# A change to a kernel

A Trainium2 kernel in raw Bass for eight cores. Each change is traced through the code before it is run; then its result is given, and at the end why.

## The inputs

From the reference program:

~~~python
D_MODEL = 1024
BATCH = 8
SEQ = 2048
DEPTH = 1
DEC_BATCH = 32
DEC_SEQ = 16
S5_GROUP = 16
S5_GROUPS = 32
S5_WIDTH = S5_GROUP * S5_GROUPS
S5_STATE = 64
LRU_WIDTH = D_MODEL
LRU_HEADS = 16
LRU_HEAD_DIM = LRU_WIDTH // LRU_HEADS
LRU_C = 8.0
CONV_W = 4
IN_COLS = 2 * S5_WIDTH + 2 * LRU_WIDTH + 2 * D_MODEL
EPS = 1e-6
DT_MIN = 1e-3
DT_MAX = 1e-1
def setup_inputs(seed: int = 0) -> dict:
    key = jax.random.key(seed)
    ks = jax.random.split(key, 32)
    f = jnp.float32
    nrm = lambda k, s, sc: sc * jax.random.normal(k, s, f)
    x_prompt = nrm(ks[0], (BATCH, SEQ, D_MODEL), 1.0)
    x_sample = nrm(ks[1], (DEC_BATCH, DEC_SEQ, D_MODEL), 1.0)
    state_s5 = nrm(ks[2], (DEPTH, DEC_BATCH, S5_GROUPS, S5_STATE, 2), 0.3)
    state_lru = nrm(ks[3], (DEPTH, DEC_BATCH, LRU_WIDTH), 0.5)
    state_conv = nrm(ks[4], (DEPTH, DEC_BATCH, CONV_W - 1, LRU_WIDTH), 1.0)
    ln_gain = 1.0 + nrm(ks[5], (DEPTH, D_MODEL), 0.05)
    w_in = nrm(ks[6], (DEPTH, D_MODEL, IN_COLS), D_MODEL ** -0.5)
    s5_lambda_re = -0.5 * jnp.exp(nrm(ks[7], (DEPTH, S5_GROUPS, S5_STATE), 0.05))
    s5_lambda_im = (math.pi * jnp.arange(S5_STATE, dtype=f)[None, None, :]
                    + nrm(ks[8], (DEPTH, S5_GROUPS, S5_STATE), 0.02))
    s5_log_dt = jax.random.uniform(ks[9], (DEPTH, S5_GROUPS), f,
                                   math.log(DT_MIN), math.log(DT_MAX))
    s5_b_re = nrm(ks[10], (DEPTH, S5_GROUPS, S5_STATE, S5_GROUP), (2.0 * S5_GROUP) ** -0.5)
    s5_b_im = nrm(ks[11], (DEPTH, S5_GROUPS, S5_STATE, S5_GROUP), (2.0 * S5_GROUP) ** -0.5)
    s5_c_re = nrm(ks[12], (DEPTH, S5_GROUPS, S5_GROUP, S5_STATE), S5_STATE ** -0.5)
    s5_c_im = nrm(ks[13], (DEPTH, S5_GROUPS, S5_GROUP, S5_STATE), S5_STATE ** -0.5)
    s5_d = nrm(ks[14], (DEPTH, S5_GROUPS, S5_GROUP), 1.0)
    w_glu = nrm(ks[15], (DEPTH, S5_WIDTH, S5_WIDTH), S5_WIDTH ** -0.5)
    b_glu = nrm(ks[16], (DEPTH, S5_WIDTH), 0.01)
    conv_w = nrm(ks[17], (DEPTH, CONV_W, LRU_WIDTH), CONV_W ** -0.5)
    conv_b = nrm(ks[18], (DEPTH, LRU_WIDTH), 0.01)
    lru_wa = nrm(ks[19], (DEPTH, LRU_HEADS, LRU_HEAD_DIM, LRU_HEAD_DIM), LRU_HEAD_DIM ** -0.5)
    lru_ba = nrm(ks[20], (DEPTH, LRU_HEADS, LRU_HEAD_DIM), 0.01)
    lru_wx = nrm(ks[21], (DEPTH, LRU_HEADS, LRU_HEAD_DIM, LRU_HEAD_DIM), LRU_HEAD_DIM ** -0.5)
    lru_bx = nrm(ks[22], (DEPTH, LRU_HEADS, LRU_HEAD_DIM), 0.01)
    a_c = jax.random.uniform(ks[23], (DEPTH, LRU_WIDTH), f, 0.9, 0.999)
    a_base = a_c ** (1.0 / LRU_C)
    lru_lambda = jnp.log(a_base) - jnp.log1p(-a_base)
    w_pa = nrm(ks[24], (DEPTH, S5_WIDTH, D_MODEL), S5_WIDTH ** -0.5)
    w_pb = nrm(ks[25], (DEPTH, LRU_WIDTH, D_MODEL), LRU_WIDTH ** -0.5)
    w_out = nrm(ks[26], (DEPTH, D_MODEL, D_MODEL), D_MODEL ** -0.5)
    final_gain = 1.0 + nrm(ks[27], (D_MODEL,), 0.05)
    return {'x_prompt': x_prompt, 'x_sample': x_sample, 'state_s5': state_s5,
            'state_lru': state_lru, 'state_conv': state_conv, 'ln_gain': ln_gain,
            'w_in': w_in, 's5_lambda_re': s5_lambda_re, 's5_lambda_im': s5_lambda_im,
            's5_log_dt': s5_log_dt, 's5_b_re': s5_b_re, 's5_b_im': s5_b_im,
            's5_c_re': s5_c_re, 's5_c_im': s5_c_im, 's5_d': s5_d, 'w_glu': w_glu,
            'b_glu': b_glu, 'conv_w': conv_w, 'conv_b': conv_b, 'lru_wa': lru_wa,
            'lru_ba': lru_ba, 'lru_wx': lru_wx, 'lru_bx': lru_bx, 'lru_lambda': lru_lambda,
            'w_pa': w_pa, 'w_pb': w_pb, 'w_out': w_out, 'final_gain': final_gain}
~~~

## The kernel

This version passes the check below. Parts that the changes do not touch are left out, as marked.

~~~python
import numpy as np
import concourse.bass as bass
import concourse.mybir as mybir
from concourse.bass_utils import run_bass_kernel_spmd
F32 = mybir.dt.float32
BF16 = mybir.dt.bfloat16
I32 = mybir.dt.int32
AF = mybir.ActivationFunctionType
ALU = mybir.AluOpType
NCORES = 8
D = 1024
NTOK = 2048 + 64
NT, HB, NU = 704, 352, 3
NC = NT // 8
NPC = 80
NBLK, NPAIR = 17, 9
RING, AHEAD = 8, 6
NXR = 12
PAD, GB = 4, 358
# ... lines 20 to 26 stand in the diff
        self.ap = ap
        self.off = off
    def take(self, shape, dt=F32):
        n = int(np.prod(shape[1:]))
        words = (n + 1) // 2 if dt == BF16 else n
        assert self.off + words <= self.ap.shape[1], (self.off, words, self.ap.shape)
        v = self.ap[:, self.off:self.off + words]
        self.off += words
        if dt != F32:
            v = v.bitcast(dt)
        if len(shape) == 3:
            v = v.rearrange("p (a b) -> p a b", b=shape[2])
        elif len(shape) == 4:
            v = v.rearrange("p (a b c) -> p a b c", b=shape[2], c=shape[3])
        return v
class Chain:
    def __init__(self, eng, sem):
        self.eng, self.sem, self.n, self.prior = eng, sem, 0, None
    def ready(self):
        if self.prior is not None:
            self.eng.wait_ge(*self.prior)
        return self.eng
    def put(self, ins, sem=None):
        if sem is None:
            self.n += 1
            ins.then_inc(self.sem, 1)
            self.prior = (self.sem, self.n)
        else:
# ... lines 55 to 105 stand in the diff
            yield "ub", j, 0
        if j > 0:
# ... lines 108 to 136 left out
def zbs(a, b):
    for n in range(a, b):
        yield "zb", n // 3, n % 3
FRONT = ("norm", "ua", "za", "zb", "ub", "merge", "out")
COLS = {"ua": 0, "za": 4, "ub": 8, "zb": 16, "ga": 24, "gb": 32, "pa": 40, "pb": 48}
def tables():
    front, side, ring = {}, {}, []
    nf = ns = 0
    for stage, k, u in plan():
        if stage in FRONT:
            front[stage, k, u] = nf
            nf += 1
        names = {"merge": ["gb", "pa", "pb"]}.get(stage, [stage])
# ... lines 150 to 156 stand in the diff
    return front, side, ring
def build_program():
    nc = bass.Bass("TRN2", target_bir_lowering=False)
    def din(name, shape, dt=F32):
        return nc.dram_tensor(name, list(shape), dt, kind="ExternalInput").ap()
# ... lines 162 to 165 left out
    def sb(name, shape, dt=F32):
        return nc.alloc_sbuf_tensor(name, list(shape), dt).ap()
    def sem(name):
        return nc.alloc_semaphore(name)
    x_all = din("x_all", [NTOK, D])
    w_in_h = din("w_in_h", [40, 128, 1024])
    w_glu_h = din("w_glu_h", [128, 4, 512])
# ... lines 173 to 177 left out
    fvec_h = din("fvec_h", [128, NFV])
    ln_h = din("ln_h", [128, D])
    fg_h = din("fg_h", [128, D])
# ... lines 181 to 189 stand in the diff
    st_halo_h = din("st_halo_h", [128, 8, 5, 3])
    st_s5_h = din("st_s5_h", [128, 2, 16, 5])
# ... lines 192 to 198 left out
    ybz_w = sb("ybz_w", [128, 8448])
    gz_w = sb("gz_w", [128, 4224])
    ring = [sb(f"ring{i}", [128, 1024], BF16) for i in range(RING)]
    wab_w = sb("wab_w", [128, 1024])
# ... lines 203 to 209 stand in the diff
    hst = sb("hst", [128, 8, 5])
    halo = sb("halo", [128, 8, 5, 3])
# ... lines 212 to 218 stand in the diff
    sza = gz_w.bitcast(BF16).rearrange("p (j t) -> p j t", j=4)
    wa_bd = wab_w[:, 0:512].bitcast(BF16).rearrange("p (a b) -> p a b", b=128)
    wx_bd = wab_w[:, 512:1024].bitcast(BF16).rearrange("p (a b) -> p a b", b=128)
    w_glu = glu_w.bitcast(BF16).rearrange("p (a b) -> p a b", b=512)
# ... lines 223 to 233 stand in the diff
    sga = [R[:, off:off + 1056].bitcast(BF16) for off in [4224 + 1056 * k for k in range(4)] + [1056 * k for k in range(4)]]
    A = Arena(R, T_off)
# ... lines 236 to 238 left out
    A = Arena(R, T_off)
# ... lines 240 to 243 left out
    xr = [A.take([128, D]) for _ in range(3)]
    fg = A.take([128, D])
# ... lines 246 to 280 stand in the diff
    cvec = A.take([128, NC])
# ... lines 282 to 287 stand in the diff
    def bc_last(ap2, n):
        return ap2.unsqueeze(2).broadcast_to([128, ap2.shape[1], n])
    def bc_mid(ap2, n):
        return ap2.unsqueeze(1).broadcast_to([128, n, ap2.shape[1]])
    def grp(ap4, two, gi):
        return ap4[two * 64:two * 64 + 64, gi, :, :].rearrange("p a b -> p (a b)")
# ... lines 294 to 297 left out
    def ss(key):
        return slot[2 + side[key] % 2]
# ... lines 300 to 315 left out
    def gated(key, u):
# ... lines 317 to 326 stand in the diff
    s_f, s_s = sem("f"), sem("s")
    s_wd = [sem(f"wd{i}") for i in range(RING)]
    s_ua, s_za, s_zb, s_ga = (sem(n) for n in ("uad", "zad", "zbd", "gad"))
    s_du = [sem(f"du{u}") for u in range(NU)]
    s_u8 = [sem(f"u8{u}") for u in range(NU)]
    s_dy = [sem(f"dy{u}") for u in range(NU)]
    s_ya = [sem(f"ya{u}") for u in range(NU)]
    s_zd, s_z1, s_v, s_spf, s_sp, s_ge, s_gsg, s_gtm, s_yg = (
        sem(n) for n in ("zd", "z1", "v", "spf", "spd", "ge", "gsgd", "gtmd", "yg"))
    s_ub, s_hp, s_cv, s_xcb, s_xcm, s_r, s_i, s_a2, s_a, s_q, s_g1, s_gg, s_gap, s_scan, s_yb, s_hst = (
        sem(n) for n in ("ubd", "hp", "cv", "xcbd", "xcmd", "r", "i", "a2d", "a", "q", "g1", "ggd", "gapd", "scan", "ybd", "hstd"))
# ... lines 338 to 341 left out
    fdone, sdone = [], []
    for stage, k, u in plan():
# ... lines 344 to 359 left out
        elif stage == "out":
            fdone.append((s_ra, k + 1))
# ... lines 362 to 368 stand in the diff
            sdone += [(s_ge, 4 * u + 2 * k + q + 1) for q in range(2)]
# ... lines 370 to 373 left out
    def sp(e):
# ... lines 375 to 377 left out
        def xload(b):
            n, r0 = rows_of(b)
# ... lines 380 to 402 stand in the diff
                    if b < NBLK:
                        xload(b)
            elif stage == "shin":
# ... lines 406 to 414 stand in the diff
            elif stage == "shout":
                e.wait_ge(s_ge, 4 * u + 4)
                e.dma_start(out=d_y[u], in_=U8[u].rearrange("p a i c -> p a (i c)")).then_inc(s_dy[u], 16)
# ... lines 418 to 449 left out
    def pe(e):
# ... lines 451 to 455 left out
        def bank_cd(key):
            s = side[key]
            if s >= 2:
                e.wait_ge(*sdone[s - 2])
            return ss(key)
# ... lines 461 to 473 left out
        e.wait_ge(s_vset, 1)
        for stage, k, u in plan():
            key = (stage, k, u)
            n3 = 3 * k + u
            if stage == "norm":
                psv = bank_ab(key).bitcast(BF16).rearrange("p (b k t) -> p b k t", b=2, t=128)
                for b in range(2 * k, min(2 * k + 2, NBLK)):
# ... lines 481 to 487 stand in the diff
                    e.wait_ge(s_hT, 3 * u + 3)
                win(stage, k, u, bank_ab(key)).then_inc(s_f, 1)
            elif stage == "ga":
                win(stage, k, u, bank_cd((stage, k, u, 0))).then_inc(s_s, 1)
            elif stage == "ub":
                if n3 == 0:
                    e.wait_ge(s_pad, 1)
# ... lines 495 to 501 left out
                if u == 2:
                    for kk in range(8):
# ... lines 504 to 523 stand in the diff
                    e.wait_ge(s_u8[u], 128)
                if u == 0:
                    e.wait_ge(s_bce, 2 * k + 2)
                for q in range(2):
                    psv = bank_cd((stage, k, u, q)).rearrange("p (b x) -> p b x", b=2)[:, :, 0:HB].rearrange("p b (g r c) -> p b g r c", g=2, r=2)
                    for gl in range(4):
                        gp = 8 * k + 4 * q + gl
                        for w in range(2):
                            g = 2 * gp + w
                            for r in range(2):
                                m = e.matmul(psv[64 * w:64 * w + 64, gl // 2, gl % 2, r, :], lhsT=BcT[:, gp, r, 64 * w:64 * w + 64],
                                             rhs=U8[u][:, g % 8, g // 8, :], start=True, stop=True)
# ... lines 536 to 554 stand in the diff
                    e.wait_ge(s_glw, 16)
# ... lines 556 to 599 left out
            elif stage == "out":
# ... lines 601 to 605 left out
                for h in range(2):
                    for kk in range(8):
# ... lines 608 to 619 stand in the diff
        def squares(k):
            for b in range(2 * k, min(2 * k + 2, NBLK)):
                m, _ = rows_of(b)
                st = statA[0:m, b % 4, :]
                e.wait_ge(s_xl[b % 4], 16 * (b // 4 + 1))
                if b >= 4:
                    e.wait_ge(s_f, front["norm", b // 2 - 2, (b // 2 - 2) // 3] + 1)
                    e.wait_ge(s_xb, b - 3)
                e.activation(out=xsb[b % 4][0:m, :], in_=xt[b % 4][0:m, :], func=AF.Square, accum_out=st[:, 0:1]).then_inc(s_sq, 1)
                e.wait_ge(s_sq, b + 1)
                e.activation(out=st[:, 1:2], in_=st[:, 0:1], func=AF.Sqrt, bias=1e-6, scale=1.0 / D).then_inc(s_sd, 1)
        squares(0)
        for stage, k, u in plan():
# ... lines 633 to 635 left out
                e.wait_ge(s_f, front[key] + 1)
# ... lines 637 to 646 stand in the diff
                if k < NPAIR - 1:
                    e.copy(out=hT[:, :, r0:r0 + 256].rearrange("p k (b t) -> p b k t", b=2), in_=psv).then_inc(s_hT, 1)
                else:
# ... lines 650 to 674 stand in the diff
                    psv = ss((stage, k, u, q)).rearrange("p (b x) -> p b x", b=2)[:, :, 0:HB].rearrange("p b (g c) -> p b g c", g=4)
                    e.activation(out=U8[u][:, :, 2 * k + q, :].rearrange("p (g w) c -> p w g c", w=2), in_=psv, func=AF.Gelu_apprx_tanh).then_inc(s_ge, 1)
            elif stage == "glu":
                for q in range(4):
                    e.wait_ge(s_s, side[stage, k, u, q] + 1)
                    g = halves(ss((stage, k, u, q)))
                    e.activation(out=g, in_=g, func=AF.Tanh, bias=hv[:, 24 + q:25 + q], scale=0.5).then_inc(s_gsg, 1)
# ... lines 682 to 749 left out
    def dve(e):
        c = Chain(e, s_vs)
        def tt(out, a, b, op, to=None):
            c.put(c.ready().tensor_tensor(out=out, in0=a, in1=b, op=op), to)
        def ts(out, a, s1, op0, s2=None, op1=None):
            if op1 is None:
                c.put(c.ready().tensor_scalar(out=out, in0=a, scalar1=s1, scalar2=None, op0=op0))
            else:
                c.put(c.ready().tensor_scalar(out=out, in0=a, scalar1=s1, scalar2=s2, op0=op0, op1=op1))
        def cp(out, a):
            c.put(c.ready().tensor_copy(out=out, in_=a))
        def norm(b):
            n, _ = rows_of(b)
            st = statA[0:n, b % 4, :]
            if b == 0:
                e.wait_ge(s_ln, 16)
            e.wait_ge(s_sd, b + 1)
# ... lines 767 to 790 stand in the diff
        ts(angt, angt, 1.0 / TWO_PI, ALU.mult)
        tt(KA, bc_last(are, NK), bc_mid(kvec, 16), ALU.mult, to=s_ka)
        tt(KG, bc_last(angt, NK), bc_mid(kvec, 16), ALU.mult)
# ... lines 794 to 843 stand in the diff
        tt(zv, zv, xv, ALU.mult)
# ... lines 845 to 851 left out
        c.put(c.ready().scalar_tensor_tensor(out=pv, in0=pv, scalar=2.0, in1=yv, op0=ALU.mult, op1=ALU.add))
        ts(clam, pv, -8.0, ALU.mult)
        ts(hv[:, 0:8], fvec[:, FV_BA:FV_BA + 8], 0.5, ALU.mult)
# ... lines 855 to 912 stand in the diff
                    e.memset(R8T[:, :, 80:88:2], 0.0).then_inc(s_vs, 1)
                    e.wait_ge(s_vs, c.n + 3)
                nf = 1 if u < 2 else 5
                for q in range(2):
                    sl = slice(4 * q, 4 * q + 4)
                    psv = ss((stage, k, u, q)).rearrange("p (b x) -> p b x", b=2)[:, :, 0:HB].rearrange("p b (g r c) -> p b g r c", g=2, r=2)
                    four = lambda ap: ap[:, sl, :].rearrange("p (b g) c -> p b g c", b=2)
                    e.wait_ge(s_s, side[stage, k, u, q] + 1)
# ... lines 921 to 1062 left out
    def pool(e):
        src = {"ua": 0, "za": 4, "ub": 8, "zb": 16, "ga": 24, "gb": 32}
        def load(n):
            name, k = wl[n]
            if n >= RING:
# ... lines 1068 to 1070 left out
                else:
                    if was == "ga":
                        e.wait_ge(s_s, side[was, kw, 2, 0] + 1)
                    else:
                        e.wait_ge(s_f, front["merge" if was == "gb" else was, kw, 2] + 1)
            if name == "pa":
                e.dma_start(out=ring[n % RING][:, 0:512], in_=w_pa_h[k]).then_inc(s_wd[n % RING], 16)
            elif name == "pb":
# ... lines 1079 to 1119 stand in the diff
                n8 = place[stage, k] + AHEAD
                if RING <= n8 < len(wl):
                    load(n8)
            elif stage == "merge" and u == 2:
                for name in ("gb", "pa", "pb"):
                    n8 = place[name, k] + AHEAD
# ... lines 1126 to 1132 stand in the diff
                e.wait_ge(s_scan, k)
                e.tensor_copy(out=hst[:, k - 1, 0:1], in_=rb[(k - 1) % 2][:, 2047:2048])
                e.tensor_copy(out=hst[:, k - 1, 1:5], in_=gaps(rb[(k - 1) % 2])[:, :, 18]).then_inc(s_hst, 1)
            elif stage == "merge" and u == 2 and 3 <= k:
                if k == 3:
                    e.wait_ge(s_ma, 12)
                    for kk in range(8):
                        e.dma_start(out=w_out[:, kk, :], in_=w_out_h[:, kk, :]).then_inc(s_wo, 16)
# ... lines 1141 to 1155 left out
def _shared_layout(inp):
# ... lines 1157 to 1193 left out
    logdt = np.broadcast_to(g("s5_log_dt")[0][:, None], (32, 64))
    d["s5prm_h"] = np.ascontiguousarray(np.stack([gp_layout(lam_re), gp_layout(lam_im), gp_layout(np.ascontiguousarray(logdt))], axis=1))
# ... lines 1196 to 1207 stand in the diff
def _state_layout(inp, core):
    f = np.float32
# ... lines 1210 to 1236 left out
    R = res.results
# ... lines 1238 to 1255 left out
~~~

## The check

Each version is built for the chip and then run in the instruction-level simulator with its race detector on. The run must end, and the outputs must be finite and agree with the reference within bounds. A version can fail by a data race, a semaphore race, a deadlock, NaN or inf, wrong values, a read of memory that it has not written, or a refusal by the build. The simulator fills memory that was never written with NaN and refuses most reads of bytes that still belong to an earlier tile.

## Change 1, to the kernel above

~~~diff
--- before.py
+++ after.py
@@ -20,7 +20,7 @@
 NG = 2 * NT + 2 * GB
 NCP = NC
 TWO_PI = float(2 * np.pi)
-KZ, KI, KC, K1, K8, NK = 0, 8, 16, 24, 25, 26
+KZ, KC, K1, K8, NK = 0, 8, 8, 15, 16
 FV_CW, FV_CB, FV_BA, FV_BX, FV_LAM, FV_BG, FV_LNG, NFV = 0, 32, 40, 48, 56, 64, 68, 76
 class Arena:
     def __init__(self, ap, off=0):
@@ -55,51 +55,59 @@
             ins.then_inc(sem, 1)
             self.prior = (sem, 1)
 def plan():
-    for u in range(NU):
-        for p in range(3 * u, 3 * u + 3):
-            if p == 4:
-                yield "bct", 1, 0
-            if p == 7:
-                yield "bct", 3, 0
-            yield "norm", p, u
-        for i in range(4):
-            yield "ua", i, u
-        yield "shin", 0, u
-        if u < 2:
-            yield "bct", 2 * u, 0
-        if u > 0:
-            yield "toep", u - 1, 0
+    for p in range(3):
+        yield "norm", p, 0
+    yield "ua", 0, 0
+    yield "ua", 1, 0
+    yield "norm", 3, 1
+    yield "ua", 2, 0
+    yield "ua", 3, 0
+    yield "shin", 0, 0
+    yield "za", 0, 0
+    yield "za", 1, 0
+    yield "norm", 4, 1
+    yield "za", 2, 0
+    yield "za", 3, 0
+    yield "norm", 5, 1
+    for i in range(4):
+        yield "ua", i, 1
+    yield "shin", 0, 1
+    yield "norm", 6, 2
+    yield "norm", 7, 2
+    for q in range(4):
+        yield "bct", q, 0
+    yield "kv", 0, 0
     yield "z", 0, 0
+    for q in range(4):
+        yield "toep", q, 0
+    yield "norm", 8, 2
     for i in range(4):
-        yield "za", i, 0
-    yield "toep", 2, 0
+        yield "za", i, 1
     yield "z", 1, 0
-    yield "za", 0, 1
-    yield "za", 1, 1
-    yield "toep", 3, 0
+    for i in range(4):
+        yield "ua", i, 2
+    yield "shin", 0, 2
     yield "y", 0, 0
-    yield "z", 0, 1
-    for i in (2, 3):
-        yield "za", i, 1
     for i in range(4):
         yield "za", i, 2
+    yield "z", 0, 1
     yield "y", 1, 0
     yield "shout", 0, 0
+    yield from zbs(0, 6)
     yield "z", 1, 1
-    yield from zbs(0, 5)
     yield "y", 0, 1
+    yield from zbs(6, 10)
+    yield "glu", 0, 0
     yield "z", 0, 2
-    yield from zbs(5, 10)
     yield "y", 1, 1
     yield "shout", 0, 1
-    yield "glu", 0, 0
+    yield from zbs(10, 15)
     yield "z", 1, 2
-    yield from zbs(10, 15)
     yield "y", 0, 2
     yield from zbs(15, 20)
+    yield "glu", 0, 1
     yield "y", 1, 2
     yield "shout", 0, 2
-    yield "glu", 0, 1
     yield from zbs(20, 24)
     for j in range(9):
         if j < 8:
@@ -150,7 +158,7 @@
         for name in names:
             if name in COLS and (name, k) not in ring:
                 ring.append((name, k))
-        parts = {"bct": 1, "toep": 1, "z": 2, "y": 2, "glu": 4, "gate": 2, "ga": 1, "merge": 2}.get(stage, 0)
+        parts = {"bct": 1, "kv": 1, "toep": 1, "z": 2, "y": 2, "glu": 4, "gate": 2, "ga": 1, "merge": 2}.get(stage, 0)
         for q in range(parts):
             side[stage, k, u, q] = ns
             ns += 1
@@ -181,9 +189,8 @@
     s5prm_h = din("s5prm_h", [128, 3, 16])
     s5b_h = din("s5b_h", [128, 2, 16, 16])
     s5c_h = din("s5c_h", [128, 2, 16, 16])
-    dvec_h = din("dvec_h", [128, 32])
+    dmask_h = din("dmask_h", [128, 512])
     ident_h = din("ident_h", [128, 128])
-    tmask_h = din("tmask_h", [128, 128])
     kvec_h = din("kvec_h", [128, NK])
     cvec_h = din("cvec_h", [128, NC])
     st_h_h = din("st_h_h", [128, 8, 5])
@@ -203,7 +210,7 @@
     glu_w = sb("glu_w", [128, 1024])
     fvec = sb("fvec", [128, NFV])
     ident = sb("ident", [128, 128])
-    identb = sb("identb", [128, 128], BF16)
+    identp = sb("identp", [128, 240], BF16)
     clam = sb("clam", [128, 8])
     hv = sb("hv", [128, 32])
     R8 = sb("R8", [128, 16])
@@ -212,7 +219,7 @@
     s5st = sb("s5st", [128, 2, 16, 5])
     statA = sb("statA", [128, 4, 4])
     statB = sb("statB", [128, NXR, 4])
-    small = sb("small", [128, 400])
+    small = sb("small", [128, 364])
     R = sb("R", [128, 24512])
     slot = [nc.alloc_psum_tensor(f"slot{i}", [128, 1024], F32).ap() for i in range(4)]
     szb = ybz_w.bitcast(BF16).rearrange("p (j t) -> p j t", j=8)
@@ -223,11 +230,13 @@
     A = Arena(R)
     ua = [A.take([128, 8, 4, NC], BF16) for _ in range(NU)]
     U8 = [A.take([128, 8, 4, NC], BF16) for _ in range(NU)]
+    U8 = [U8[2], U8[0], U8[1]]
     T_off = A.off
     ZR, ZI, WR, WI, S1, S2 = (A.take([128, 8, NC]) for _ in range(6))
     Sp = [[A.take([128, 8, NC], BF16) for _ in range(2)] for _ in range(2)]
     T_end = A.off
     CC, CS, R8T = (A.take([128, 16, NC]) for _ in range(3))
+    K_off = A.off
     Toep = A.take([128, 32, 128], BF16)
     BcT = A.take([128, 16, 2, 128], BF16)
     Cc2 = A.take([128, 16, 2, 128], BF16)
@@ -246,35 +255,26 @@
     xr += [glu_w, wab_w] + [R[:, 1056 * k:1056 * k + D] for k in range(3)] + [gz_w[:, D * k:D * k + D] for k in range(4)]
     w_out = R[:, 4224:4224 + 4096].bitcast(BF16).rearrange("p (a b) -> p a b", b=1024)
     junkB = ybz_w[:, 0:512].bitcast(BF16)
-    xt = [gz_w[:, 1024 * i:1024 * i + 1024] for i in range(4)]
-    A = Arena(ybz_w)
-    xsb = [A.take([128, D], BF16) for _ in range(4)]
-    ln = A.take([128, D])
-    Gz = [[A.take([128, 4, 8, 16], BF16) for _ in range(2)], [A.take([128, 4, 8, 16], BF16)]]
-    Gz[1].append(Arena(wab_w, 672).take([128, 4, 8, 16], BF16))
-    TA2, TB2 = A.take([128, 4, 8, 16]), Arena(glu_w).take([128, 4, 8, 16])
-    Gi = [[A.take([128, 4, 8, 16]) for _ in range(2)] for _ in range(2)]
-    Cc = [[A.take([128, 4, 8, 16]) for _ in range(2)] for _ in range(2)]
+    xt = [R[:, 2816 + 1024 * i:2816 + 1024 * i + 1024] for i in range(4)]
+    ln = wab_w
     b2 = glu_w[:, 0:512].rearrange("p (r a b) -> p r a b", r=2, b=16)
     c2 = glu_w[:, 512:1024].rearrange("p (r a b) -> p r a b", r=2, b=16)
-    T1 = wab_w[:, 0:512].rearrange("p (a b) -> p a b", b=128)
-    tmask = wab_w[:, 512:640]
-    dvec = wab_w[:, 640:672]
-    U2 = R[:, 4224 + 2816:4224 + 4224]
-    A = Arena(U2)
+    A = Arena(ybz_w, 4224)
+    xsb = [A.take([128, D], BF16) for _ in range(4)]
+    TA, TB = (A.take([128, 8, 8, 16]) for _ in range(2))
+    Kv = TA.rearrange("p a b c -> p (a b c)")[:, 0:256].bitcast(BF16)
+    A = Arena(R[:, T_off:T_end])
+    Gz = [A.take([128, 16, 8, 16]) for _ in range(2)]
     PWre, PWim = (A.take([128, 16, NK]) for _ in range(2))
     Bre, Bim = (A.take([128, 16, 16]) for _ in range(2))
-    A = Arena(R[:, 2816:4224])
-    TA, TB = (A.take([128, 4, 8, 16]) for _ in range(2))
-    A = Arena(R[:, T_off:T_end])
+    dmask = A.take([128, 512])
+    A = Arena(R[:, K_off:])
     KA, KG, MAG = (A.take([128, 16, NK]) for _ in range(3))
     pNI = A.take([128, 16, NK], I32)
     pNF, pHS, PC, PS_, FRK = (A.take([128, 16, NK]) for _ in range(5))
     tb = A.take([128, 16, 16])
-    A = Arena(R[:, T_off:T_end])
-    CHT, FRC = (A.take([128, 16, NC]) for _ in range(2))
-    cNI = A.take([128, 16, NC], I32)
-    cHS = CC
+    CHT = A.take([128, 16, NC])
+    cNI, FRC, cHS = CS.bitcast(I32), CC, CC
     A = Arena(small)
     prm = A.take([128, 3, 16])
     kvec = A.take([128, NK])
@@ -282,6 +282,7 @@
     dt_, are, angt, nr, t1, t2, den, cre, cim, FRK8 = (A.take([128, 16]) for _ in range(10))
     yv, av, xv, zv, z2, pv = (A.take([128, 8]) for _ in range(6))
     lam_re, lam_im, logdt = prm[:, 0, :], prm[:, 1, :], prm[:, 2, :]
+    ncim = sb("ncim", [128, 16, 16])
     tmpR, tmpI = small[:, 0:40].rearrange("p (a b) -> p a b", b=5), small[:, 40:80].rearrange("p (a b) -> p a b", b=5)
     front, side, wl = tables()
     place = {key: n for n, key in enumerate(wl)}
@@ -317,10 +318,10 @@
         return ss(key).rearrange("p (b x) -> p b x", b=2)[:, :, 0:wide(u)]
     s_par, s_ln, s_small, s_mid = (sem(n) for n in ("par", "lnl", "smalls", "mid"))
     s_glw, s_wab = sem("glw"), sem("wab")
-    s_vs, s_dt, s_ka, s_mag, s_fr, s_hs, s_ch, s_hs2, s_av, s_xv = (
-        sem(n) for n in ("vs", "dt", "ka", "mag", "fr", "hs", "ch", "hs2", "avd", "xvd"))
-    s_pw, s_gz, s_bc, s_bce, s_pf, s_gi, s_cc, s_c2, s_tp, s_tm, s_te = (
-        sem(n) for n in ("pw", "gz", "bc", "bce", "pf", "gid", "ccd", "c2d", "tp", "tm", "te"))
+    s_vs, s_dt, s_ka, s_mag, s_fr, s_hs, s_ch, s_hs2, s_av, s_xv, s_r8 = (
+        sem(n) for n in ("vs", "dt", "ka", "mag", "fr", "hs", "ch", "hs2", "avd", "xvd", "r8d"))
+    s_pw, s_gz, s_bce, s_c2, s_nc, s_kv, s_te = (
+        sem(n) for n in ("pw", "gz", "bce", "c2d", "ncd", "kvd", "te"))
     s_vset = sem("vset")
     s_xl = [sem(f"xl{i}") for i in range(4)]
     s_sq, s_sd, s_rcp, s_xb, s_hT, s_pad = (sem(n) for n in ("sq", "sd", "rcp", "xb", "hTd", "pad"))
@@ -362,7 +363,9 @@
         elif stage == "bct":
             sdone.append((s_bce, k + 1))
         elif stage == "toep":
-            sdone.append((s_tm, k + 1))
+            sdone.append((s_te, 2 * k + 2))
+        elif stage == "kv":
+            sdone.append((s_kv, 2))
         elif stage == "z":
             sdone += [(s_zd, 2 * (2 * u + k) + q + 1) for q in range(2)]
         elif stage == "y":
@@ -380,23 +383,11 @@
             if b >= 4:
                 e.wait_ge(s_xb, b - 3)
             e.dma_start(out=xt[b % 4][0:n, :], in_=x_all[r0:r0 + n, :]).then_inc(s_xl[b % 4], 16)
-        e.dma_start(out=prm, in_=s5prm_h).then_inc(s_par, 16)
-        e.dma_start(out=kvec, in_=kvec_h).then_inc(s_par, 16)
-        e.dma_start(out=cvec, in_=cvec_h).then_inc(s_par, 16)
         xload(0)
+        e.dma_start(out=ln, in_=ln_h).then_inc(s_ln, 16)
         xload(1)
-        e.dma_start(out=b2, in_=s5b_h).then_inc(s_small, 16)
-        e.dma_start(out=c2, in_=s5c_h).then_inc(s_small, 16)
-        e.dma_start(out=ident, in_=ident_h).then_inc(s_small, 16)
-        e.dma_start(out=fvec, in_=fvec_h).then_inc(s_small, 16)
-        e.dma_start(out=ln, in_=ln_h).then_inc(s_ln, 16)
         xload(2)
         xload(3)
-        e.dma_start(out=tmask, in_=tmask_h).then_inc(s_mid, 16)
-        e.dma_start(out=dvec, in_=dvec_h).then_inc(s_mid, 16)
-        e.dma_start(out=hst, in_=st_h_h).then_inc(s_mid, 16)
-        e.dma_start(out=halo, in_=st_halo_h).then_inc(s_mid, 16)
-        e.dma_start(out=s5st, in_=st_s5_h).then_inc(s_mid, 16)
         for stage, k, u in plan():
             if stage == "norm":
                 for b in (2 * k + 4, 2 * k + 5):
@@ -406,9 +397,8 @@
                 e.wait_ge(s_ua, 4 * u + 4)
                 e.dma_start(out=d_u[u], in_=ua[u].rearrange("p t i c -> p t (i c)")).then_inc(s_du[u], 16)
                 e.wait_ge(s_du[u], 16)
-                if u == 2:
-                    e.wait_ge(s_gz, 8)
-                    e.wait_ge(s_cc, 8)
+                if u > 0:
+                    e.wait_ge(s_xb, NBLK)
                 for t in range(8):
                     e.dma_start(out=U8[u][16 * t:16 * t + 16].rearrange("p a i c -> p a (i c)"),
                                 in_=d_u[u].rearrange("(g h) t x -> t h g x", g=8)[t]).then_inc(s_u8[u], 16)
@@ -481,7 +471,7 @@
                     n, _ = rows_of(b)
                     e.wait_ge(s_xb, b + 1)
                     for kk in range(8):
-                        m = e.transpose(out=psv[:, b % 2, kk, 0:n], in_=xsb[b % 4][0:n, kk * 128:(kk + 1) * 128], identity=identb[0:n, 0:n])
+                        m = e.transpose(out=psv[:, b % 2, kk, 0:n], in_=xsb[b % 4][0:n, kk * 128:(kk + 1) * 128], identity=identp[0:n, 0:n])
                 m.then_inc(s_f, 1)
             elif stage in ("ua", "za", "zb"):
                 if stage == "ua" and k == 0:
@@ -504,20 +494,28 @@
                         m = e.matmul(sample_v(key)[:, :, 3:19], lhsT=w[:, kk, :], rhs=hT[:, kk, PAD + 2048:PAD + NTOK].rearrange("p (s l) -> p s l", l=16), start=kk == 0, stop=kk == 7)
                 m.then_inc(s_f, 1)
             elif stage == "bct":
-                psv = bank_cd((stage, k, u, 0))[:, 0:512].bitcast(BF16).rearrange("p (g r x) -> p g r x", g=4, r=2)
-                e.wait_ge(s_gz, 2 * k + 2)
+                psv = bank_cd((stage, k, u, 0)).rearrange("p (g r x) -> p g r x", g=4, r=2)
+                e.wait_ge(s_gz, k // 2 + 1)
                 for gi in range(4):
                     for r in range(2):
-                        m = e.transpose(out=psv[:, gi, r, :], in_=Gz[k % 2][r][:, gi, :, :].rearrange("p a b -> p (a b)"), identity=identb)
+                        m = e.transpose(out=psv[:, gi, r, :], in_=Gz[r][:, 4 * k + gi, :, :].rearrange("p a b -> p (a b)"), identity=ident)
+                m.then_inc(s_s, 1)
+            elif stage == "kv":
+                psv = bank_cd((stage, k, u, 0)).rearrange("p (w x) -> p w x", w=2)
+                e.wait_ge(s_nc, 1)
+                for gp in range(16):
+                    for w in range(2):
+                        h = slice(64 * w, 64 * w + 64)
+                        o = psv[:, w, 16 * gp:16 * gp + 16]
+                        e.matmul(o, lhsT=Gz[0][h, gp, :, :].rearrange("p a b -> p (a b)"), rhs=c2[h, 0, gp, :], start=True, stop=False)
+                        m = e.matmul(o, lhsT=Gz[1][h, gp, :, :].rearrange("p a b -> p (a b)"), rhs=ncim[h, gp, :], start=False, stop=True)
                 m.then_inc(s_s, 1)
             elif stage == "toep":
-                psv = bank_cd((stage, k, u, 0)).rearrange("p (w g x) -> p w g x", w=2, g=4)
-                e.wait_ge(s_gi, 2 * k + 2)
-                e.wait_ge(s_cc, 2 * k + 2)
-                for w in range(2):
-                    for gi in range(4):
-                        e.matmul(psv[:, w, gi, :], lhsT=grp(Gi[k % 2][0], w, gi), rhs=grp(Cc[k % 2][0], w, gi), start=True, stop=False)
-                        m = e.matmul(psv[:, w, gi, :], lhsT=grp(Gi[k % 2][1], w, gi), rhs=grp(Cc[k % 2][1], w, gi), start=False, stop=True)
+                out = bank_cd((stage, k, u, 0))
+                e.wait_ge(s_kv, 2)
+                for h in range(2):
+                    lag = 16 * (7 - 2 * k - h)
+                    m = e.matmul(out[:, 512 * h:512 * h + 512], lhsT=identp[:, lag:lag + 128], rhs=Kv, start=True, stop=True)
                 m.then_inc(s_s, 1)
             elif stage == "z":
                 if k == 0:
@@ -536,19 +534,21 @@
                     m.then_inc(s_s, 1)
             elif stage == "y":
                 if u == 0:
-                    e.wait_ge(s_te, 2 * k + 2)
-                    e.wait_ge(s_c2, 4 * k + 4)
+                    e.wait_ge(s_te, 8)
+                    e.wait_ge(s_c2, 4)
                 e.wait_ge(s_sp, 2 * u + k + 1)
                 for q in range(2):
                     psv = bank_cd((stage, k, u, q)).rearrange("p (b x) -> p b x", b=2)[:, :, 0:HB].rearrange("p b (g c) -> p b g c", g=4)
                     i = 2 * k + q
-                    for gl in range(4):
-                        for w in range(2):
-                            g = 8 * i + 2 * gl + w
-                            gp, h = 4 * i + gl, slice(64 * w, 64 * w + 64)
-                            e.matmul(psv[:, w, gl, :], lhsT=Toep[:, g, :], rhs=U8[u][:, g % 8, g // 8, :], start=True, stop=False)
-                            e.matmul(psv[:, w, gl, :], lhsT=Cc2[h, gp, 0, :], rhs=Sp[k][0][h, 4 * q + gl, :], start=False, stop=False)
-                            m = e.matmul(psv[:, w, gl, :], lhsT=Cc2[h, gp, 1, :], rhs=Sp[k][1][h, 4 * q + gl, :], start=False, stop=True)
+                    for term in range(3):
+                        for gl in range(4):
+                            for w in range(2):
+                                g = 8 * i + 2 * gl + w
+                                gp, h = 4 * i + gl, slice(64 * w, 64 * w + 64)
+                                if term == 0:
+                                    m = e.matmul(psv[:, w, gl, :], lhsT=Toep[:, 16 * w + gp, :], rhs=U8[u][:, g % 8, g // 8, :], start=True, stop=False)
+                                else:
+                                    m = e.matmul(psv[:, w, gl, :], lhsT=Cc2[h, gp, term - 1, :], rhs=Sp[k][term - 1][h, 4 * q + gl, :], start=False, stop=term == 2)
                     m.then_inc(s_s, 1)
             elif stage == "glu":
                 if u == 0:
@@ -608,12 +608,21 @@
                         m = e.matmul(out[0:n, 512 * h:512 * h + 512], lhsT=mT[:, kk, r0:r0 + n], rhs=w_out[:, kk, 512 * h:512 * h + 512], start=kk == 0, stop=kk == 7)
                 m.then_inc(s_f, 1)
     def act(e):
-        e.wait_ge(s_par, 48)
+        e.dma_start(out=prm, in_=s5prm_h).then_inc(s_par, 16)
+        e.dma_start(out=kvec, in_=kvec_h).then_inc(s_par, 16)
+        e.dma_start(out=fvec, in_=fvec_h).then_inc(s_small, 16)
+        e.dma_start(out=b2, in_=s5b_h).then_inc(s_small, 16)
+        e.dma_start(out=ident, in_=ident_h).then_inc(s_small, 16)
+        e.dma_start(out=cvec, in_=cvec_h).then_inc(s_mid, 16)
+        e.dma_start(out=c2, in_=s5c_h).then_inc(s_mid, 16)
+        e.dma_start(out=dmask, in_=dmask_h).then_inc(s_mid, 16)
+        e.dma_start(out=hst, in_=st_h_h).then_inc(s_mid, 16)
+        e.dma_start(out=halo, in_=st_halo_h).then_inc(s_mid, 16)
+        e.dma_start(out=s5st, in_=st_s5_h).then_inc(s_mid, 16)
+        e.wait_ge(s_par, 32)
         e.activation(out=dt_, in_=logdt, func=AF.Exp).then_inc(s_dt, 1)
         e.wait_ge(s_ka, 1)
         e.activation(out=MAG, in_=KA, func=AF.Exp).then_inc(s_mag, 1)
-        e.wait_ge(s_av, 1)
-        e.activation(out=xv, in_=av, func=AF.Exp, scale=-1.0).then_inc(s_xv, 1)
         e.wait_ge(s_fr, 1)
         e.activation(out=PS_, in_=FRK, func=AF.Sin, scale=TWO_PI).then_inc(s_hs, 1)
         e.activation(out=pHS, in_=FRK, func=AF.Sin, scale=TWO_PI / 2).then_inc(s_hs, 1)
@@ -637,10 +646,22 @@
             if stage == "norm":
                 if k + 1 < NPAIR:
                     squares(k + 1)
-                if k == 3:
+                if k == 4:
                     e.wait_ge(s_ch, 1)
                     e.activation(out=CS, in_=FRC, func=AF.Sin, scale=TWO_PI).then_inc(s_hs2, 1)
+                    e.wait_ge(s_hs2, 1)
                     e.activation(out=cHS, in_=FRC, func=AF.Sin, scale=TWO_PI / 2).then_inc(s_hs2, 1)
+                    e.wait_ge(s_hs2, 2)
+                    e.activation(out=cHS, in_=cHS, func=AF.Square).then_inc(s_hs2, 1)
+                    e.wait_ge(s_hs2, 3)
+                    e.activation(out=CC, in_=cHS, func=AF.Identity, scale=-2.0, bias=1.0).then_inc(s_hs2, 1)
+                    e.wait_ge(s_r8, 1)
+                    e.copy(out=R8T[:, :, 1:NC], in_=bc_last(R8, NC - 1)).then_inc(s_hs2, 1)
+                    e.wait_ge(s_mid, 96)
+                    e.activation(out=ncim, in_=c2[:, 1, :, :], func=AF.Identity, scale=-1.0).then_inc(s_nc, 1)
+                if k == 8:
+                    e.wait_ge(s_av, 1)
+                    e.activation(out=xv, in_=av, func=AF.Exp, scale=-1.0).then_inc(s_xv, 1)
                 e.wait_ge(s_f, front[key] + 1)
                 r0 = PAD + 256 * k
                 psv = fs(key).bitcast(BF16).rearrange("p (b k t) -> p b k t", b=2, t=128)
@@ -650,25 +671,24 @@
                     e.copy(out=hT[:, :, r0:r0 + 64], in_=psv[:, 0, :, 0:64]).then_inc(s_hT, 1)
             elif stage == "ua":
                 if u == 2:
-                    e.wait_ge(s_gz, 8)
+                    e.wait_ge(s_xb, NBLK)
                 e.copy(out=ua[u][:, :, k, :].rearrange("p t (b c) -> p b t c", b=2),
                        in_=halves(fs(key)).rearrange("p b (c t) -> p b t c", t=8)).then_inc(s_ua, 1)
             elif stage == "za":
                 e.activation(out=unit(sza[:, k, :], u).rearrange("p (t b c) -> p b t c", t=8, b=2),
                              in_=halves(fs(key)).rearrange("p b (c t) -> p b t c", t=8), func=AF.Silu).then_inc(s_za, 1)
             elif stage == "zb":
-                if n == 0:
-                    e.wait_ge(s_te, 4)
-                    e.wait_ge(s_cc, 8)
+                if n == 12:
+                    e.wait_ge(s_s, side["toep", 3, 0, 0] + 1)
                 e.activation(out=two(unit(szb[:, k, :], u)), in_=halves(fs(key)), func=AF.Silu).then_inc(s_zb, 1)
             elif stage == "bct":
                 e.wait_ge(s_s, side[stage, k, u, 0] + 1)
-                e.copy(out=BcT[:, 4 * k:4 * k + 4, :, :].rearrange("p a r x -> p (a r x)"),
-                       in_=ss((stage, k, u, 0))[:, 0:512].bitcast(BF16)).then_inc(s_bce, 1)
+                e.copy(out=BcT[:, 4 * k:4 * k + 4, :, :].rearrange("p a r x -> p (a r x)"), in_=ss((stage, k, u, 0))).then_inc(s_bce, 1)
             elif stage == "toep":
-                e.wait_ge(s_cc, 2 * k + 2)
-                for r in range(2):
-                    e.copy(out=Cc2[:, 4 * k:4 * k + 4, r, :], in_=Cc[k % 2][r].rearrange("p g a b -> p g (a b)")).then_inc(s_c2, 1)
+                e.wait_ge(s_s, side[stage, k, u, 0] + 1)
+                for h in range(2):
+                    t = 2 * k + h
+                    e.copy(out=Toep[:, :, 16 * t:16 * t + 16], in_=ss((stage, k, u, 0))[:, 512 * h:512 * h + 512].rearrange("p (g x) -> p g x", x=16)).then_inc(s_te, 1)
             elif stage == "y":
                 for q in range(2):
                     e.wait_ge(s_s, side[stage, k, u, q] + 1)
@@ -767,24 +787,22 @@
             e.reciprocal(out=st[:, 2:3], in_=st[:, 1:2]).then_inc(s_rcp, 1)
             e.wait_ge(s_rcp, b + 1)
             e.scalar_tensor_tensor(out=xsb[b % 4][0:n, :], in0=xt[b % 4][0:n, :], scalar=st[:, 2:3], in1=ln[0:n, :], op0=ALU.mult, op1=ALU.mult).then_inc(s_xb, 1)
-        def gz(q):
+        def family(half, k0, Xre, Xim):
+            G = slice(8 * half, 8 * half + 8)
             def pw(p):
-                return p[:, 4 * q:4 * q + 4, KZ:KZ + 8].unsqueeze(3).broadcast_to([128, 4, 8, 16])
+                return p[:, G, k0:k0 + 8].unsqueeze(3).broadcast_to([128, 8, 8, 16])
             def bb(x):
-                return x[:, 4 * q:4 * q + 4, :].unsqueeze(2).broadcast_to([128, 4, 8, 16])
-            if q >= 2:
-                e.wait_ge(s_s, side["bct", q - 2, 0, 0] + 1)
-            tt(TA, pw(PWre), bb(Bre), ALU.mult)
-            tt(TB, pw(PWim), bb(Bim), ALU.mult)
-            c.put(c.ready().tensor_tensor(out=Gz[q % 2][0], in0=TA, in1=TB, op=ALU.subtract), None)
-            c.ready().wait_ge(s_vs, c.n)
-            tt(TA, pw(PWre), bb(Bim), ALU.mult)
-            tt(TB, pw(PWim), bb(Bre), ALU.mult)
-            c.ready().tensor_tensor(out=Gz[q % 2][1], in0=TA, in1=TB, op=ALU.add).then_inc(s_gz, 1)
-            e.wait_ge(s_gz, 2 * q + 1)
-            e.tensor_copy(out=nr[:, 0:1], in_=nr[:, 1:2]).then_inc(s_gz, 1)
-            c.prior = (s_gz, 2 * q + 2)
+                return x[:, G, :].unsqueeze(2).broadcast_to([128, 8, 8, 16])
+            tt(TA, pw(PWre), bb(Xre), ALU.mult)
+            tt(TB, pw(PWim), bb(Xim), ALU.mult)
+            yield G
+            tt(TA, pw(PWre), bb(Xim), ALU.mult)
+            tt(TB, pw(PWim), bb(Xre), ALU.mult)
+            yield G
+        flat = lambda ap: ap.rearrange("p a b c -> p a (b c)")
         e.memset(hT[:, :, 0:PAD], 0.0).then_inc(s_pad, 1)
+        e.memset(identp[:, 128:240], 0.0).then_inc(s_pad, 1)
+        e.memset(R8T[:, :, 0:1], 0.0).then_inc(s_pad, 1)
         e.wait_ge(s_dt, 1)
         tt(are, lam_re, dt_, ALU.mult)
         tt(angt, lam_im, dt_, ALU.mult)
@@ -794,50 +812,79 @@
         cp(pNI, KG)
         cp(pNF, pNI)
         tt(FRK, KG, pNF, ALU.subtract, to=s_fr)
-        e.wait_ge(s_small, 64)
-        lamv = fvec[:, FV_LAM:FV_LAM + 8]
-        ts(yv, lamv, -1.0, ALU.mult)
-        tt(av, yv, lamv, ALU.max, to=s_av)
-        c.put(c.ready().tensor_copy(out=identb, in_=ident), s_vset)
+        e.wait_ge(s_small, 48)
+        c.put(c.ready().tensor_copy(out=identp[:, 0:128], in_=ident), s_vset)
         cp(FRK8, FRK[:, :, K8])
         tt(nr, lam_re, lam_re, ALU.mult)
         tt(t2, lam_im, lam_im, ALU.mult)
         tt(den, nr, t2, ALU.add)
         c.put(c.ready().reciprocal(out=den, in_=den))
+        norm(0)
         e.wait_ge(s_mag, 1)
-        cp(R8, MAG[:, :, K8])
+        c.put(c.ready().tensor_copy(out=R8, in_=MAG[:, :, K8]), s_r8)
         e.wait_ge(s_hs, 2)
         tt(PWim, MAG, PS_, ALU.mult)
         tt(pHS, pHS, pHS, ALU.mult)
         ts(PC, pHS, -2.0, ALU.mult, 1.0, ALU.add)
         tt(PWre, MAG, PC, ALU.mult)
+        norm(1)
         lbim = PWim[:, :, K1]
         ts(nr, PWre[:, :, K1], -1.0, ALU.add)
         tt(t1, nr, lam_re, ALU.mult)
         tt(t2, lbim, lam_im, ALU.mult)
         tt(t1, t1, t2, ALU.add)
+        norm(2)
         tt(cre, t1, den, ALU.mult)
         tt(t1, lbim, lam_re, ALU.mult)
         tt(t2, nr, lam_im, ALU.mult)
         tt(t1, t1, t2, ALU.subtract)
         tt(cim, t1, den, ALU.mult)
+        norm(3)
         bre, bim = b2[:, 0, :, :], b2[:, 1, :, :]
         tt(Bre, bc_last(cre, 16), bre, ALU.mult)
         tt(tb, bc_last(cim, 16), bim, ALU.mult)
         tt(Bre, Bre, tb, ALU.subtract)
+        norm(4)
         tt(Bim, bc_last(cre, 16), bim, ALU.mult)
         tt(tb, bc_last(cim, 16), bre, ALU.mult)
-        tt(Bim, Bim, tb, ALU.add, to=s_pw)
-        norm(0)
-        norm(1)
+        tt(Bim, Bim, tb, ALU.add)
+        norm(5)
+        e.wait_ge(s_mid, 96)
         tt(CHT, bc_last(FRK8, NC), bc_mid(cvec, 16), ALU.mult)
+        norm(6)
         cp(cNI, CHT)
         cp(FRC, cNI)
-        norm(2)
+        norm(7)
         tt(FRC, CHT, FRC, ALU.subtract, to=s_ch)
-        norm(3)
-        norm(4)
-        norm(5)
+        for half in range(2):
+            norm(8 + 4 * half)
+            for r, G in enumerate(family(half, KZ, Bre, Bim)):
+                m = c.ready().tensor_tensor(out=flat(Gz[r][:, G]), in0=flat(TA), in1=flat(TB), op=ALU.add if r else ALU.subtract)
+                if r:
+                    m.then_inc(s_gz, 1)
+                    c.prior = (s_gz, half + 1)
+                else:
+                    c.put(m)
+                norm(9 + 4 * half + r)
+            norm(11 + 4 * half)
+        norm(16)
+        lamv = fvec[:, FV_LAM:FV_LAM + 8]
+        ts(yv, lamv, -1.0, ALU.mult)
+        tt(av, yv, lamv, ALU.max, to=s_av)
+        for half in range(2):
+            for r, G in enumerate(family(half, KC, c2[:, 0, :, :], c2[:, 1, :, :])):
+                o = Cc2[:, G, r, :]
+                if r == 0:
+                    m = c.ready().tensor_tensor(out=o, in0=flat(TA), in1=flat(TB), op=ALU.subtract)
+                else:
+                    m = c.ready().scalar_tensor_tensor(out=o, in0=flat(TA), scalar=-1.0, in1=flat(TB), op0=ALU.mult, op1=ALU.subtract)
+                m.then_inc(s_c2, 1)
+                c.prior = (s_c2, 2 * half + r + 1)
+        c.ready()
+        e.wait_ge(s_s, side["kv", 0, 0, 0] + 1)
+        for w in range(2):
+            psv = ss(("kv", 0, 0, 0)).rearrange("p (w x) -> p w x", w=2)[:, w, 0:256]
+            e.tensor_tensor(out=Kv[:, 256 * w:256 * w + 256], in0=psv, in1=dmask[:, 256 * w:256 * w + 256], op=ALU.add).then_inc(s_kv, 1)
         e.wait_ge(s_xv, 1)
         ts(zv, xv, 2.0, ALU.add)
         c.put(c.ready().reciprocal(out=zv, in_=zv))
@@ -855,58 +902,21 @@
         ts(hv[:, 8:16], fvec[:, FV_BX:FV_BX + 8], 0.5, ALU.mult)
         ts(hv[:, 16:24], clam, 0.5, ALU.mult)
         ts(hv[:, 24:28], fvec[:, FV_BG:FV_BG + 4], 0.5, ALU.mult)
-        gz(0)
-        norm(6)
-        norm(7)
-        gz(1)
-        norm(8)
-        norm(9)
-        norm(10)
-        norm(11)
-        e.wait_ge(s_hs2, 2)
-        tt(cHS, cHS, cHS, ALU.mult)
-        ts(CC, cHS, -2.0, ALU.mult, 1.0, ALU.add)
-        cp(R8T, bc_last(R8, NC))
-        c.put(c.ready().memset(R8T[:, :, 0:1], 0.0))
-        gz(2)
-        norm(12)
-        norm(13)
-        gz(3)
-        norm(14)
-        norm(15)
-        norm(16)
         c.ready()
+        e.wait_ge(s_hs2, 5)
         for stage, k, u in plan():
             key = (stage, k, u)
             n = 3 * k + u
-            if stage == "toep":
-                e.wait_ge(s_s, side[stage, k, u, 0] + 1)
-                if k == 0:
-                    e.wait_ge(s_mid, 80)
-                psv = ss((stage, k, u, 0)).rearrange("p (w g x) -> p w g x", w=2, g=4)
-                for w in range(2):
-                    if k + w > 0:
-                        e.wait_ge(s_te, 2 * k + w)
-                    m = e.tensor_tensor(out=T1, in0=psv[:, w, :, :], in1=tmask.unsqueeze(1).broadcast_to([128, 4, 128]), op=ALU.mult)
-                    if w == 0:
-                        m.then_inc(s_pf, 1)
-                        e.wait_ge(s_pf, k + 1)
-                    else:
-                        m.then_inc(s_tm, 1)
-                        e.wait_ge(s_tm, k + 1)
-                    for gi in range(4):
-                        g = 2 * (4 * k + gi) + w
-                        m = e.scalar_tensor_tensor(out=Toep[:, g, :], in0=ident, scalar=dvec[:, g:g + 1], in1=T1[:, gi, :], op0=ALU.mult, op1=ALU.add)
-                    m.then_inc(s_te, 1)
-            elif stage == "z":
+            if stage == "z" and (k, u) == (0, 0):
+                for q in range(4):
+                    e.wait_ge(s_s, side["bct", q, 0, 0] + 1)
+            if stage == "z":
                 v = 2 * u + k
                 G = slice(8 * k, 8 * k + 8)
                 cc, cs, r8 = CC[:, G, :], CS[:, G, :], R8T[:, G, :]
                 fl = lambda ap: ap.rearrange("p a c -> p (a c)")
                 if v > 0:
                     e.wait_ge(s_sp, v)
-                if v == 0:
-                    e.wait_ge(s_mid, 80)
                 if v == 4:
                     for tab in (CC, CS):
                         e.tensor_copy(out=tab[:, :, 80:88].rearrange("p a (s c) -> p a s c", c=2), in_=tab[:, :, 0:2].unsqueeze(2).broadcast_to([128, 16, 4, 2])).then_inc(s_vs, 1)
@@ -1079,41 +1089,11 @@
                 e.dma_start(out=ring[n % RING], in_=w_pb_h[k]).then_inc(s_wd[n % RING], 16)
             else:
                 e.dma_start(out=ring[n % RING], in_=w_in_h[src[name] + k]).then_inc(s_wd[n % RING], 16)
-        def family(q, k0, Xre, Xim, O, done):
-            def pw(p):
-                return p[:, 4 * q:4 * q + 4, k0:k0 + 8].unsqueeze(3).broadcast_to([128, 4, 8, 16])
-            def bb(x):
-                return x[:, 4 * q:4 * q + 4, :].unsqueeze(2).broadcast_to([128, 4, 8, 16])
-            if q >= 2:
-                e.wait_ge(s_s, side["toep", q - 2, 0, 0] + 1)
-                e.wait_ge(s_c2, 2 * q - 2)
-            neg = done is s_cc
-            for im in range(2):
-                e.tensor_tensor(out=TA2, in0=pw(PWre), in1=bb(Xim if im else Xre), op=ALU.mult).then_inc(s_fam, 1)
-                e.tensor_tensor(out=TB2, in0=pw(PWim), in1=bb(Xre if im else Xim), op=ALU.mult).then_inc(s_fam, 1)
-                fam[0] += 2
-                e.wait_ge(s_fam, fam[0])
-                if im and neg:
-                    e.tensor_scalar(out=TA2, in0=TA2, scalar1=-1.0, scalar2=None, op0=ALU.mult).then_inc(s_fam, 1)
-                    fam[0] += 1
-                    e.wait_ge(s_fam, fam[0])
-                op = ALU.add if im and not neg else ALU.subtract
-                e.tensor_tensor(out=O[im], in0=TA2, in1=TB2, op=op).then_inc(done, 1)
-                e.wait_ge(done, 2 * q + im + 1)
-        fam = [0]
-        s_fam = sem("fam")
         for n in range(4):
             load(n)
-        e.wait_ge(s_pw, 1)
-        family(0, KI, Bre, Bim, Gi[0], s_gi)
         e.wait_ge(s_xb, 4)
         for n in range(4, RING):
             load(n)
-        family(0, KC, c2[:, 0, :, :], c2[:, 1, :, :], Cc[0], s_cc)
-        for q in range(1, 4):
-            family(q, KI, Bre, Bim, Gi[q % 2], s_gi)
-            family(q, KC, c2[:, 0, :, :], c2[:, 1, :, :], Cc[q % 2], s_cc)
-        e.dma_start(out=w_glu, in_=w_glu_h).then_inc(s_glw, 16)
         for stage, k, u in plan():
             n = 3 * k + u
             if stage in COLS and u == 2:
@@ -1126,7 +1106,10 @@
                     if RING <= n8 < len(wl):
                         load(n8)
             if stage == "z" and u == 1 and k == 0:
-                e.wait_ge(s_te, 8)
+                e.wait_ge(s_c2, 4)
+                e.wait_ge(s_kv, 2)
+                e.dma_start(out=w_glu, in_=w_glu_h).then_inc(s_glw, 16)
+                e.wait_ge(s_xb, NBLK)
                 e.dma_start(out=wa_bd, in_=wa_h).then_inc(s_wab, 16)
                 e.dma_start(out=wx_bd, in_=wx_h).then_inc(s_wab, 16)
             elif stage == "rec" and k > 0:
@@ -1196,12 +1179,13 @@
     d["s5b_h"] = np.ascontiguousarray(np.stack([gp_layout(g("s5_b_re")[0]), gp_layout(g("s5_b_im")[0])], axis=1))
     cT = lambda c: gp_layout(np.ascontiguousarray(c.transpose(0, 2, 1)))
     d["s5c_h"] = np.ascontiguousarray(np.stack([cT(g("s5_c_re")[0]), cT(g("s5_c_im")[0])], axis=1))
-    dd = g("s5_d")[0]
-    d["dvec_h"] = np.ascontiguousarray(np.tile(dd.T, (8, 1)))
+    dd = g("s5_d")[0].reshape(16, 2, 16)
+    dm = np.zeros((8, 16, 2, 16, 16), f)
+    for ch in range(16):
+        dm[7, ch, :, :, ch] = dd[:, :, ch].T
+    d["dmask_h"] = np.ascontiguousarray(dm.reshape(128, 512))
     d["ident_h"] = np.eye(128, dtype=f)
-    tl = np.arange(128) // 16
-    d["tmask_h"] = (tl[None, :] >= tl[:, None]).astype(f)
-    kv = np.concatenate([np.arange(7, -1, -1), -np.arange(1, 9), np.arange(1, 9), [1], [8]]).astype(f)
+    kv = np.concatenate([np.arange(7, -1, -1), np.arange(1, 9)]).astype(f)
     d["kvec_h"] = np.ascontiguousarray(np.broadcast_to(kv[None, :], (128, NK)))
     d["cvec_h"] = np.ascontiguousarray(np.broadcast_to(np.arange(1, NCP + 1, dtype=f)[None, :], (128, NCP)))
     return d
~~~

### Trace

1. The hunks in order:
   - Constants: `NK` 26 to 16, `KI` gone, `K1`=15, `K8`=16−1 becomes `KC, K1, K8, NK = 8, 8, 15, 16` with `KZ`=0. So `K1`=8, `K8`=15.
   - `plan()`: a new stage order; a new stage `kv`, which has one part in the side slots.
   - Inputs: `dmask_h` replaces `dvec_h` and `tmask_h`.
   - SBUF: `identp` [128,240], `small` 364, new `ncim`.
   - Overlays: `U8` rotated; `xt` moved into `R` at 2816; `ln` = `wab_w`; `xsb`, `TA`, `TB` in `ybz_w`; `Gz`, `PW*`, `B*`, `dmask` over `T_off:T_end`; scratch at `K_off`.
   - Semaphores: `s_r8`, `s_nc`, `s_kv` new; several removed. `sdone` follows.
   - SP: small loads move to ACT; `shin` for u>0 waits on `s_xb`.
   - PE: fp32 `bct` transposes, `kv` matmuls, shifted `toep` matmuls, `y` reordered by term.
   - ACT: table work, `R8T`, `ncim`, and evacuation of `Toep`.
   - DVE: norms interleaved with setup; families of halves; masking of `Kv`.
   - Pool: families removed; the `w_glu` load moves.
   - Host: `dmask_h`, shorter `kvec_h`.

2. Constants. `kv` holds 7..0 at 0–7 and 1..8 at 8–15. `K1`=8 selects power 1 and `K8`=15 selects power 8. Both agree with the names.

3. Arenas.
   - `R`: `ua` takes 3×1408 = 4224 words and `U8` another 4224, so `T_off` is 8448. Six 704-word tiles and four 352-word tiles reach `T_end` = 14080. Three 1408-word tables reach `K_off` = 18304.
   - The `T_off` overlay takes 4096 + 512 + 512 + 512 = 5632 words, exactly the span.
   - The `K_off` scratch takes 768 + 256 + 1280 + 256 + 1408 = 3968 of 6208.
   - `small` takes 48 + 16 + 88 + 160 + 48 = 360 of 364.
   - `xsb`, `TA` and `TB` end at 4224 + 2048 + 2048 = 8320 of 8448.
   All fit.

4. SBUF total. Growth is 120 − 64 + 256 − 36 = 276 words, 1104 bytes per partition. The declaration of `hT` is left out, so the total cannot be formed.

5. Does `xt` collide with `ua` or `U8`? `xt` covers words 2816–6912. `ua[2]` is 2816–4224. After the rotation `U8[0]` is 7040–8448, `U8[1]` is 4224–5632 and `U8[2]` is 5632–7040. So `ua[2]`, `U8[1]` and `U8[2]` may be written only when the row blocks loaded into the `xt` words that they share have been normalised. ACT guards `ua[2]` by `e.wait_ge(s_xb, NBLK)`; SP guards the two `U8` buffers by `if u > 0: e.wait_ge(s_xb, NBLK)`. The memory is protected. Whether the wait can be met is a separate question.

6. Can SP meet that wait at u=1? `s_xb` rises by one in each `norm(b)`, b = 0..16, so the value 17 needs `norm(16)`.
   - SP begins with `xload(0)` to `xload(3)`. Then, walking the plan, at `norm` k it loads `for b in (2 * k + 4, 2 * k + 5)` when `b < NBLK`.
   - Norm 0 gives blocks 4 and 5; norm 3 gives 10 and 11; norm 4 gives 12 and 13; norm 5 gives 14 and 15; norm 6 gives block 16.
   - The plan now reads `yield "norm", 5, 1`, the four `ua` of u=1, `yield "shin", 0, 1`, and only then `yield "norm", 6, 2`.
   - SP reaches `shin` (0,1) having issued blocks 0–15. It passes `s_ua` ≥ 8, issues the store of `d_u[1]`, passes `s_du[1]`, and then waits for `s_xb` ≥ 17.

7. Can block 16 arrive another way? ACT's new DMAs load only `prm`, `kvec`, `fvec`, `b2`, `ident`, `cvec`, `c2`, `dmask`, `hst`, `halo` and `s5st`. Pool's printed loads are weights. `x_all` is loaded into `xt` by `xload` alone, and `xload(16)` stands behind the wait on the same in-order SP stream. `squares(8)` on ACT waits `e.wait_ge(s_xl[b % 4], 16 * (b // 4 + 1))`, which for b=16 is `s_xl[0]` ≥ 80. Blocks 0, 4, 8 and 12 supply only 64. So `s_sd` stops at 16, DVE stays in `norm(16)` at `e.wait_ge(s_sd, b + 1)` = 17, and `s_xb` stays at 16. The cycle is SP → DVE → ACT → SP. No timing avoids it.

8. Do earlier accesses race before that point?
   - `xload(b)` waits `s_xb` ≥ b−3 before it reuses `xt[b % 4]`, and `norm` of that block follows ACT's `Square` through `s_sd`.
   - `ln` is waited by `s_ln` in `norm(0)`.
   - `FRC` shares `CC` and `cNI` shares `CS`. ACT waits `s_ch` before `Sin` writes `CS`, then chains `s_hs2` 1, 2, 3 through the in-place `cHS`.
   - `R8T[:, :, 1:NC]` waits `s_r8`; `ncim` waits `s_mid` ≥ 96, which is six DMAs of 16.
   - `BcT` lies over `FRK`, `tb` and `CHT`. ACT has passed `s_ch` by then, after their last reads.
   These close.

9. `bct`, `kv` and `toep`. The fp32 transposes fill 1024 words of a slot, 128 columns each. `kv` keeps w=0 and w=1 in separate banks, so the two row tiles do not share one. In `toep` the lag runs from 112 to 0, and `identp[:, lag:lag + 128]` ends at 240 at most, all of it written by the copy and the memset. These accesses close too.

10. The reordered `y`. In one bank (fixed w) term 0 issues `start=True` for gl = 0, 1, 2, 3; terms 1 and 2 follow with `start=False`. The Trainium skill's page "PSUM — Partial Sum Buffer" says that a first matmul clears the written bits of the whole 2 KiB bank over the quadrants it writes. Each gl takes 88 columns of the same bank. So the start at gl=3 clears the bits of gl 0–2, and their term 1 overwrites the `Toep` product in place of adding to it. Only gl=3 keeps its sum. On a chip this would give finite wrong values. `y` (0,0) stands after `ua` u=2, which needs `hT` of block 16, so execution never gets that far.

11. Rest of the change. `zb` waits for the `toep` 3 matmuls at n=12, when k=4 first reaches word 4224 of `ybz_w`, so `Kv` is safe there. Pool waits `s_c2` ≥ 4 and `s_kv` ≥ 2 before `w_glu`, whose memory holds `c2`, and `s_xb` ≥ 17 before `wab_w`, whose memory holds `ln`.

12. Weighing. The wait for 17 normalised blocks in `shin` of u=1, placed before SP issues the load of the seventeenth, stops the kernel on every schedule. The lost partial sums in `y` are certain as well but lie behind it. The open point is the unseen space total. The forecast is a deadlock.

Verdict before the run: it deadlocks (chance of passing: 2 in 100).

### Result

The version deadlocked.

~~~text
DeadlockException: Deadlock detected!
simulate(): machine quiescent with 5 timeline(s) still parked — deadlock:
  Core 0: ACT waits for SP, SP waits for DVE, DVE waits for ACT.
  Core 0: ACT is stuck at I-4566 (EventSemaphore, just before kernel.py:637): xl0 (Sem125) is 64 and must be >= 80. SP I-99 (DMACopy, kernel.py:385) would add 16, but comes 10 instructions after I-89, where SP is stuck.
  Core 0: SP is stuck at I-89 (EventSemaphore, just before kernel.py:403): xb (Sem132) is 16 and must be >= 17. DVE I-5384 (TensorScalarPtr, kernel.py:789) would add 1, but comes 3 instructions after I-5381, where DVE is stuck.
  Core 0: DVE is stuck at I-5381 (EventSemaphore, just before kernel.py:787): sd (Sem130) is 16 and must be >= 17. ACT I-4571 (Activation, kernel.py:639) would add 1, but comes 5 instructions after I-4566, where ACT is stuck.
  Core 0: PL is stuck at I-6442 (EventSemaphore, just before kernel.py:1091): f (Sem135) is 20 and must be >= 26. PE I-758 (Matmult, kernel.py:474) would add 1, but comes 147 instructions after I-611, where PE is stuck; 101 more instructions would add to it.
  Core 0: PE is stuck at I-611 (EventSemaphore, just before kernel.py:501): bce (Sem119) is 0 and must be >= 1. ACT I-4575 (TensorCopy, kernel.py:686) would add 1, but comes 9 instructions after I-4566, where ACT is stuck; 3 more instructions would add to it.
~~~

## Why change 1 failed

Another version passed the same check. Against the failing version (the hunks that bear on the fault; 2 others are left out):

~~~diff
--- before.py
+++ after.py
@@ -390,8 +390,8 @@
         xload(3)
         for stage, k, u in plan():
             if stage == "norm":
-                for b in (2 * k + 4, 2 * k + 5):
-                    if b < NBLK:
+                for b in range(2 * k + 4, NBLK if k == 5 else 2 * k + 6):
+                    if k <= 5:
                         xload(b)
             elif stage == "shin":
                 e.wait_ge(s_ua, 4 * u + 4)
@@ -546,9 +546,9 @@
                                 g = 8 * i + 2 * gl + w
                                 gp, h = 4 * i + gl, slice(64 * w, 64 * w + 64)
                                 if term == 0:
-                                    m = e.matmul(psv[:, w, gl, :], lhsT=Toep[:, 16 * w + gp, :], rhs=U8[u][:, g % 8, g // 8, :], start=True, stop=False)
+                                    m = e.matmul(psv[:, w, gl, :], lhsT=Toep[:, 16 * w + gp, :], rhs=U8[u][:, g % 8, g // 8, :], start=gl == 0, stop=False)
                                 else:
-                                    m = e.matmul(psv[:, w, gl, :], lhsT=Cc2[h, gp, term - 1, :], rhs=Sp[k][term - 1][h, 4 * q + gl, :], start=False, stop=term == 2)
+                                    m = e.matmul(psv[:, w, gl, :], lhsT=Cc2[h, gp, term - 1, :], rhs=Sp[k][term - 1][h, 4 * q + gl, :], start=False, stop=term == 2 and gl == 3)
                     m.then_inc(s_s, 1)
             elif stage == "glu":
                 if u == 0:
~~~

The rule comes from the code: SP runs its stream in order, so a wait cannot depend on a load that SP issues later. At `shin` with u=1, SP executes the new `if u > 0: e.wait_ge(s_xb, NBLK)`, which needs 17. By then `for b in (2 * k + 4, 2 * k + 5)` has loaded only up to block 15, at norm 5. Block 16 belongs to norm 6, which the new plan places after `yield "shin", 0, 1`.

So `xl0` stays at 64 (blocks 0, 4, 8, 12). ACT in `squares(8)` needs 80, DVE in `norm(16)` sees `sd` at 16 and needs 17, and `xb` stays at 16. PE and Pool are parked as a consequence.

The earlier passing kernel had no such wait: `xt` lay in `gz_w`, off the `U8` buffers.

The repair issues blocks 14, 15 and 16 at norm 5, by `NBLK if k == 5`. Block 16's own wait is `s_xb` ≥ 13, and DVE reaches `norm(12)` without it. This cures the cycle and keeps the wait that protects `U8`.

A chip would hang too: the Trainium skill's page on debugging hangs names unsatisfiable semaphore waits as a cause.

The trace in hindsight. The forecast was right. Steps 6 and 7 decided it, and the message repeats their numbers: 64 against 80, 16 against 17 twice. Two false phrases stand in step 1. One is "`K1`=15": the new `K1` is 8 and `K8` is 15, as step 2 has it. The other is "masking of `Kv`": DVE adds `dmask` to the PSUM result with `op=ALU.add`, and the host fills `dmask_h` with the `s5_d` values, so nothing is masked. Neither phrase bears on the forecast. Step 4 left the space total open, and the run shows that the build accepted it. Step 7 spoke only of Pool's printed loads; the message names SP's DMACopy as the missing increment. Step 10's second fault was not run, since execution stopped earlier. The passing version lacks it: `start=gl == 0` clears each bank once, so later groups find clear bits and overwrite, an idiom of the PSUM page.

To carry over. When a reordered schedule adds a wait for all blocks to the queue that also loads them, list that queue's instructions in order and check that the last load stands before the wait.
